# A change to a kernel

A Trainium2 kernel in raw Bass. Each change is traced through the code before it is run; then its result is given, and at the end why.

## The inputs

From the reference program:

~~~python
D_MODEL = 1024
BATCH = 1
SEQ = 256
DEPTH = 1
ATTN_HEAD_DIM = 64
ATTN_HEADS = D_MODEL // ATTN_HEAD_DIM
ATTN_KV_HEADS = ATTN_HEADS // 4
ATTN_GROUP = ATTN_HEADS // ATTN_KV_HEADS
WINDOW = 128
MLSTM_HEADS = 8
MLSTM_V_DIM = D_MODEL // MLSTM_HEADS
MLSTM_QK_DIM = MLSTM_V_DIM // 2
MLSTM_CHUNK = 64
CONV_WIDTH = 4
GATE_SOFTCAP = 15.0
D_FF = ((8 * D_MODEL // 3 + 127) // 128) * 128
FFN_RESIDUAL_WEIGHT = 0.5
NORM_EPS = 1e-6
SZ_AQ = ATTN_HEADS * ATTN_HEAD_DIM
SZ_AK = ATTN_KV_HEADS * ATTN_HEAD_DIM
SZ_AV = ATTN_KV_HEADS * ATTN_HEAD_DIM
SZ_MQ = MLSTM_HEADS * MLSTM_QK_DIM
SZ_MK = MLSTM_HEADS * MLSTM_QK_DIM
SZ_MV = MLSTM_HEADS * MLSTM_V_DIM
SZ_MO = MLSTM_HEADS * MLSTM_V_DIM
SZ_MI = MLSTM_HEADS
SZ_MF = MLSTM_HEADS
SZ_GATES = 2 * D_MODEL
F_OFFSET = SPLIT_POINTS[7]
IN_WIDTH = SPLIT_POINTS[8] + SZ_GATES
MEM_TOKENS = 256
EPS = 1e-6
GLA_HEADS = 4
GLA_DK = 64
GLA_DV = 128
GLA_GATE_RANK = 16
GLA_GATE_NORM = 16.0
GLA_CHUNK = 64
MLA_HEADS = 8
MLA_V = 64
def setup_inputs(seed=0):
    out = dict(first_inputs(seed))
    for name, value in second_inputs(seed + 1).items():
        if name != "x":
            out[name + "_2"] = value
    return out
def setup_inputs(seed=0):
    import zlib
    import numpy as np
    out = dict(_drawn_inputs(seed))
    spreads = {}
    factors = {'attn_sinks': 7.427,
     'mlstm_head_norm': 2.941,
     'norm_mix_2': 3.087,
     'gla_gate_b_2': 2.87,
     'gla_out_norm_2': 7.546,
     'mla_q_a_norm_2': 8.0,
     'mla_kv_a_norm_2': 8.0,
     'mla_q_norm_2': 8.0,
     'mla_k_norm_2': 8.0,
     'norm_xa_2': 8.0,
     'norm_mem_2': 8.0,
     'xa_q_norm_2': 8.0,
     'xa_k_norm_2': 8.0,
     'norm_ffn_2': 13.47,
     'ffn_conv_b_2': 18.749}
    for name, (base, spread) in spreads.items():
        noise = np.random.default_rng([zlib.crc32(name.encode()), seed]).standard_normal(out[name].shape)
        drawn = base * np.exp(spread * noise) if base else spread * noise
        out[name] = __import__('jax').numpy.asarray(drawn.astype(out[name].dtype))
    for name, factor in factors.items():
        out[name] = (out[name] * factor).astype(out[name].dtype)
    return out
~~~

## The kernel

This version passes the check below. Parts that the changes do not touch are left out, as marked.

~~~python
import numpy as np
import concourse.bass as bass
from concourse import mybir
from contextlib import ExitStack
P = 128
T = 256
TB = T // P
D = 1024
DC = D // P
FF = 2816
FC = FF // P
FP = FC // 2
SLAB = 11 * 256
VEC_LOADS, SMALL_LOADS = 27, 11
GW = 256 + 16
# ... lines 16 to 22 left out
V_FFN1, V_MIX, V_FFN2, V_FINAL, V_MIX2, V_XA, V_MEM, V_FFN3 = 0, 8, 16, 24, 32, 40, 48, 56
# ... lines 24 to 35 left out
def first_numbers():
    slab, acc, s, n = {}, {}, 0, 0
# ... lines 38 to 76 left out
WIDE = ("n3", "n8")
# ... lines 78 to 94 left out
def build(nc, A, consts, out):
    f32, f32r, i32 = mybir.dt.float32, mybir.dt.float32r, mybir.dt.int32
    ALU, ACT = mybir.AluOpType, mybir.ActivationFunctionType
    MUL, ADD, SUB, MAX, MIN = ALU.mult, ALU.add, ALU.subtract, ALU.max, ALU.min
    SLAB0, ACC0, SLABS = first_numbers()
    ctx = ExitStack()
    with ctx:
        def sb(name, shape, dt=f32, scope=ctx):
            return scope.enter_context(nc.sbuf_tensor(name, shape, dt))
        sems = {}
        def S(name):
            name = SHARED.get(name, (name, 0))[0]
            if name not in sems:
                sems[name] = ctx.enter_context(nc.semaphore("s_" + name))
            return sems[name]
        def signal(name, count):
# ... lines 111 to 118 stand in the diff
        sq = sb("sq", [P, 4, 512])
        cst = sb("cst", [P, C_ALL])
        vec = sb("vec", [P, 256])
        std = sb("std", [P, 512])
        rstd = sb("rstd", [P, 512])
        bav = sb("bav", [P, 256])
        with ExitStack() as sc:
            bmv = sb("bmv", [P, 1024], scope=sc)
        with ExitStack() as sc:
            xkt = sb("xkt", [P, 2, 512], scope=sc)
        with ExitStack() as sc:
            stt_ = sb("stt_", [P, 3, 2, P], scope=sc)
# ... lines 131 to 188 left out
        with ExitStack() as sc:
            xraw = sb("xraw", [P, TB, D], scope=sc)
        with ExitStack() as sc:
            sigo = sb("sigo", [P, 8, T], scope=sc)
            gate = sb("gate", [P, 16, T], scope=sc)
# ... lines 194 to 216 left out
                mgs = sb("mgs", [P, 512], scope=s2)
            with ExitStack() as s2:
                ch = sb("ch", [P, DC, T], f32r, scope=s2)
                cl = sb("cl", [P, DC, T], f32r, scope=s2)
# ... lines 221 to 228 stand in the diff
                gpad = sb("gpad", [P, 2, T + 2], scope=s2)
                gcv = sb("gcv", [P, 512], scope=s2)
                vraw = sb("vraw", [P, 2, P], scope=s2)
            with ExitStack() as s2:
                memraw = sb("memraw", [P, TB, D], scope=s2)
        with ExitStack() as sc:
# ... lines 235 to 239 left out
            prob2 = sb("prob2", [P, 2, 4, T], scope=sc)
            probT2 = sb("probT2", [P, 2, 512], scope=sc)
            ketok = sb("ketok", [P, TB, 256], scope=sc)
            sog = sb("sog", [P, TB, 512], scope=sc)
            xkf = sb("xkf", [P, 4, T], scope=sc)
# ... lines 245 to 253 left out
                att = sb("att", [P, 2, 512], scope=s1)
                dec = sb("dec", [P, 8], scope=s1)
            with ExitStack() as s1:
                mh = sb("mh", [P, DC, T], f32r, scope=s1)
                ml = sb("ml", [P, DC, T], f32r, scope=s1)
# ... lines 259 to 266 stand in the diff
        def col(n, lo=0, hi=P):
            return vec[lo:hi, n:n + 1]
        def pairs(t, j):
            return t[:, 2 * j:2 * j + 2, :].rearrange("p c t -> p (c t)")
        def rpair(t, j):
            return t[:, :, :].rearrange("p c t -> p (c t)")[:, bass.ds(j * 512, 512)]
        def f(ap):
            return ap.bitcast(f32)
# ... lines 275 to 277 left out
        X_BANKS = (Q[1], Q[2], Q[3], Q[5])
# ... lines 279 to 285 left out
        xtok = ytok
# ... lines 287 to 300 left out
        def lo_ready(eng, s, i, half):
            eng.wait_ge(*signal("w_lo", 2 * s + half + 1 + 4 * i))
        def slab_used(eng, s, i=0, half=1):
            eng.wait_ge(*signal("w_used", 2 * s + half + 1 + 4 * i))
        def acc_freed(eng, n, i=0):
            eng.wait_ge(*signal(f"acc_free{n % 2}", n // 2 + 1 + i))
        def free_sem(n):
            return S(f"acc_free{n % 2}")
        def halves(nk):
            return (0, (nk + 1) // 2), ((nk + 1) // 2, nk)
# ... lines 311 to 322 left out
        VALUES = SLAB0["wkv"] + 1
# ... lines 324 to 340 left out
        def split_hi(act, s, i=0, only=None):
# ... lines 342 to 346 left out
            slot = s % 2
# ... lines 348 to 355 left out
            for half, (a, b) in enumerate(halves(nk)):
# ... lines 357 to 362 left out
                nc.scalar.activation(wh[:, slot, a * nw:b * nw], raw[:, slot, a * nw:b * nw],
                                     ACT.Copy).then_inc(S("w_hi"), 1)
        def split_lo(dve, s, i=0, only=None):
            if s >= SLABS:
                return
            slot = s % 2
# ... lines 369 to 375 left out
            for half, (a, b) in enumerate(halves(nk)):
                if only is not None and half != only:
                    continue
                dve.wait_ge(*signal("w_hi", 2 * s + half + 1 + 4 * i))
                nc.vector.tensor_tensor(wl[:, slot, a * nw:b * nw], raw[:, slot, a * nw:b * nw],
                                        f(wh[:, slot, a * nw:b * nw]), SUB).then_inc(S("w_lo"), 1)
        block = ctx.enter_context(nc.Block())
        @block.sync
        def _(sp):
# ... lines 385 to 454 left out
            def feed_forward(up, down, gate_w, up_w, down_w):
# ... lines 456 to 458 left out
                if s0 == 0:
                    for half in range(2):
                        sp.dma_start(raw[:, 1, half * 1024:(half + 1) * 1024].rearrange("p (k c) -> p k c", k=4),
                                     u[:, 4 * half:4 * half + 4, 0:256]).then_inc(S("raw1" if half else "raw_second"), 16)
# ... lines 463 to 483 left out
            wide = raw[:, VALUES % 2, 0:8 * GW].rearrange("p (k c) -> p k c", k=8)
            sp.dma_start(wide[:, :, 0:256], win[:, :, I_AV:I_AV + 256]).then_inc(S(f"raw{VALUES % 2}"), 16)
            sp.dma_start(wide[:, :, 256:GW], win[:, :, I_MI:I_MI + 16]).then_inc(S("gates_in"), 16)
# ... lines 487 to 500 left out
            sp.dma_start(memraw[:, :, :], A["mem_2"][0].rearrange("(b p) c -> p b c", p=P)).then_inc(S("mem_in"), 16)
# ... lines 502 to 519 left out
            for q in range(3):
                c = slice(q * 256, (q + 1) * 256)
                acc_freed(sp, ACC0["f3d"] + q)
                sp.dma_start(rows_out[:, :, c], xtok[:, :, c]).then_inc(S("stored"), 16)
            for b in range(TB):
                sp.wait_ge(*signal("res", b + 1))
                sp.dma_start(rows_out[:, b, 768:D], xtok[:, b, 768:D]).then_inc(S("stored"), 16)
            sp.wait_ge(*signal("stored", 16 * 5))
        @block.tensor
        def _(pe):
            mm = nc.tensor.matmul
# ... lines 531 to 561 left out
            def norm_everywhere(st):
                pe.wait_ge(*signal(st + "_hs", 1))
                mm(Q[0][:, 0:T], ones, sq[:, 0, 0:T], start=True, stop=True).then_inc(S(st + "_ss"), 1)
            def norm_spread(st):
                pe.wait_ge(*signal(st + "_rc", 1))
                last = 4 if st == "n5" else 2
# ... lines 568 to 587 left out
            def product(s, i, nk, n, xh, xl, k0=0, first=True, last=True, tokens=False,
                        before=None, width=P, part=None, used=(1, 1), nw=256, c0=0, narrow=None, high=None, own=False):
                o, slot = L[n % 2], s % 2
                for half, (ka, kb) in enumerate(halves(nk)):
                    if part is not None and half != part:
                        continue
                    if before is not first_slab:
                        lo_ready(pe, s, i, half)
                    sweeps = ((0, 1, 2),) if high is None else ((0, 2), (1,))
                    for sweep, k in [(sweep, k) for sweep in sweeps for k in range(ka, kb)]:
                        if sweep == (0, 2):
                            high(k)
                        elif before is not None:
                            before(k)
                        if own and k == 0:
                            mm(o[0:32, 0:T], wh[:, slot, c0:c0 + 32], xh[:, k0, :], start=True, stop=True, skip_group_check=True)
                        if narrow is not None and narrow[0] == k:
                            mm(narrow[1][0:32, 0:T], wh[:, slot, k * nw + c0:k * nw + c0 + 32], xh[:, k0 + k, :],
                               start=True, stop=True, skip_group_check=True)
                        for m in range(2):
                            rows = P if m == 0 else width
                            dst = o[0:rows, m * T:(m + 1) * T]
                            st = first and k == 0 and m == 0 and sweep[0] == 0
                            en_ = last and k == nk - 1 and m == 1 and sweep == sweeps[-1]
                            if tokens:
                                c = slice(k * 256, (k + 1) * 256)
                                t = slice(m * P, (m + 1) * P)
                                xa, xb = xh[:, k0 + k, t], xl[:, k0 + k, t]
                                three = ((xa, wh[:, slot, c]), (xb, wh[:, slot, c]), (xa, wl[:, slot, c]))
                            else:
                                c = slice(k * nw + c0 + m * P, k * nw + c0 + m * P + rows)
                                xa, xb = xh[:, k0 + k, :], xl[:, k0 + k, :]
                                three = ((wh[:, slot, c], xa), (wh[:, slot, c], xb), (wl[:, slot, c], xa))
                            for q in sweep:
                                a, b = three[q]
# ... lines 623 to 628 stand in the diff
                product(s, 0, 8, n, xh, xl, before=first_slab if st == "n1" else normed_input(st),
                        high=high_input(st) if st == "n8" else None)
                if st == "n1":
                    product(s + 1, 0, 8, n + 1, xh, xl, before=lambda k: k == 4 and norm_spread(st))
                    return
                if st in WIDE:
                    open_acc(n + 1)
                    product(s + 1, 0, 8, n + 1, xh, xl, before=lambda k: k == 1 and (st == "n8" and rows_of_x(), norm_everywhere(st)))
# ... lines 637 to 639 left out
                if extra is not None:
                    product(s + 1, 0, 8, n + 1, xh, xl, before=lambda k: (late(st)(k), extra(k)))
                else:
                    product(s + 1, 0, 8, n + 1, xh, xl, before=late(st))
            def by_pairs(name, st, xh, xl):
                s, n = SLAB0[name], ACC0[name]
                for k in range(4):
                    open_acc(n + k)
# ... lines 648 to 654 stand in the diff
                        lo_ready(pe, s + r, 0, half)
                        order = [(k, m) for k in range(ka, kb) for m in range(2)]
                        if r + half == 2:
                            order = [(k, m) for m in range(2) for k in range(ka, kb)]
                        for k, m in order:
                            c, t = slice(k * 256, (k + 1) * 256), slice(m * P, (m + 1) * P)
                            xa, xb = hh[:, 11 * r + k, t], hl[:, 11 * r + k, t]
                            for q, (a, b) in enumerate(((xa, wh[:, slot, c]), (xb, wh[:, slot, c]), (xa, wl[:, slot, c]))):
                                ins = mm(banks[m][:, 0:T], a, b, start=r + k + q == 0, stop=r == 1 and k == 10 and q == 2,
                                         skip_group_check=True)
                            if r == 1 and (k, m) == (10, 0):
                                ins.then_inc(S("first_rows"), 1)
                        ins.then_inc(S("w_used"), 1)
            def feed_forward(up, down, st, between=None, tokens=False):
                s, n = SLAB0[up], ACC0[up]
                opening(up, st, ah, al)
                for r in range(2):
                    pe.wait_ge(free_sem(n + r), (n + r - 2) // 2 + 2)
                    product(s + r, 1, 8, n + r, ah, al, narrow=(2, Q[5 if st == "n8" else 4]) if r == 0 else None)
                with pe.Fori(2, FP) as i:
                    for r in range(2):
                        pe.wait_ge(free_sem(n + r), (n + r - 2) // 2 + 1 + i)
                        product(s + r, i, 8, n + r, ah, al)
                s, n = SLAB0[down], ACC0[down]
                for q in range(4):
                    open_acc(n + q)
                    if tokens and q == 3:
                        last_columns(s + 6, n + 3)
                        break
# ... lines 684 to 691 stand in the diff
                def do_scores(u):
                    if u >= 1:
                        pe.wait_ge(*signal(st + "_mx", 4 * u))
                    for hh_ in range(4):
                        q, k = scores(u, hh_)
                        w = k.shape[1]
                        ins = mm(Q[hh_ % 2][:, (hh_ // 2) * 256:(hh_ // 2) * 256 + w], q, k,
                                 start=True, stop=True, skip_group_check=True)
# ... lines 700 to 709 left out
                def do_outputs(u):
# ... lines 711 to 714 left out
                    for lo, hi, o0, hs in outputs:
                        for b in range(units[u]):
# ... lines 717 to 719 left out
                            ins = mm(bank[lo:hi, o0:o0 + P * len(hs)], v, x, start=b == 0 and o0 == 0,
                                     stop=b == units[u] - 1, skip_group_check=True)
                    ins.then_inc(S(st + "_pv"), 1)
                return do_scores, do_transposes, do_outputs
            def turning(n):
                for _ in range(n):
                    mm(Q[0][:, 0:P], stmp[:, 0, 0:P], stmp[:, 0, 0:P], start=True, stop=True, skip_group_check=True)
# ... lines 727 to 731 left out
            def transpose_in(src, st, banks, pieces=range(4)):
                for j in pieces:
                    for c in range(2):
                        for b in range(TB):
                            o = (c * TB + b) * P
                            k = 2 * j + c
                            ins = nc.tensor.transpose(banks[j][:, o:o + P], src[:, b, k * P:(k + 1) * P], ident)
                    ins.then_inc(S(st), 1)
# ... lines 740 to 762 left out
            banks, slot = (L[(n + 1) % 2], Q[5]), VALUES % 2
            for half, (ka, kb) in enumerate(halves(8)):
# ... lines 765 to 772 left out
                ins.then_inc(S("w_used"), 1)
# ... lines 774 to 815 left out
            def m_numerators(g):
# ... lines 817 to 819 left out
                for n, h in enumerate(M_HEADS[g]):
                    first, second = numer(g, 0)[:, n, :], numer(g, 1)[:, n, :]
# ... lines 822 to 825 left out
            def mlstm_hooks(m):
# ... lines 827 to 829 left out
                return {0: lambda k: k == 3 and gate_rows(),
# ... lines 831 to 833 left out
                        19: lambda k: (k == 2 and m_numerators(1), k == 5 and m_numerators(2))}.get(m)
            s, n = SLAB0["wmqk"], ACC0["wmqk"]
            pe.wait_ge(*signal("keys", 1))
            for m in range(MIX):
# ... lines 838 to 847 left out
                product(s + m, 0, 8, n + m, ah, al, tokens=4 <= m < 8, before=mlstm_hooks(m))
            def attention_projection(k):
                open_acc(ACC0["pa"] + k)
                product(SLAB0["pa"] + k, 0, 8, ACC0["pa"] + k, eh, el, before=normed_input("at") if k == 0 else None, own=k in (0, 2))
# ... lines 852 to 861 left out
            m_transposes()
            attention_projection(2)
            attention_projection(3)
            by_pairs("pm", "mo", bh, bl)
            by_pairs("wo", "mg", ch, cl)
# ... lines 867 to 873 stand in the diff
                for b in range(TB):
                    mm(Q[1][:, b:b + 1], sq[:, 2, b * P:(b + 1) * P], ones[:, 0:1], start=b == 0, stop=True,
                       skip_group_check=True)
                pe.wait_ge(*signal("kpe", 1))
                for b in range(TB):
# ... lines 879 to 881 left out
            def query_sums():
                pe.wait_ge(*signal("kv_rd", 1))
                acc_freed(pe, ACC0["w2"] + 1)
                for c in range(2):
                    for b in range(TB):
                        ins = mm(Q[1][:, 2 + b:3 + b], sq[:, 3, c * T + b * P:c * T + (b + 1) * P], ones[:, 0:1],
                                 start=c + b == 0, stop=c == 1, skip_group_check=True)
                ins.then_inc(S("qs_ps"), 1)
            def gate_logits():
                acc_freed(pe, ACC0["w2"])
                for c in range(2):
                    ins = mm(Q[0][:, c * T:(c + 1) * T], w2g[0:16, c * P:(c + 1) * P], alr,
                             start=c == 0, stop=True, skip_group_check=True)
# ... lines 895 to 903 left out
            product(s, 0, 8, n, ah, al, before=normed_input("n5"), high=high_input("n5"), width=64)
            open_acc(n + 1)
            product(s + 1, 0, 8, n + 1, ah, al, before=latent_hook)
# ... lines 907 to 909 left out
            pe.wait_ge(*signal("mem_lo", 4))
            lo_ready(pe, s, 0, 1)
            for j in range(4):
# ... lines 913 to 918 left out
                else:
                    ins.then_inc(S("w_used"), 2)
# ... lines 921 to 924 left out
            for j in range(4):
# ... lines 926 to 936 left out
                else:
                    ins.then_inc(S("w_used"), 2)
# ... lines 939 to 1146 left out
        def _(act):
# ... lines 1148 to 1180 left out
            def stage_loop(name, nslabs, evac, st=None):
                s, n = SLAB0[name], ACC0[name]
                def body(i, last):
                    for r in range(2):
                        if last and r == 1:
# ... lines 1186 to 1188 left out
                        if st is not None and isinstance(i, int) and i == 0 and r == 1:
                            norm_root(st)
                        if evac is not None:
                            slab_used(act, s + r, i)
                            evac(i, r)
                looped(act, nslabs // 2, body, peel=st is not None and nslabs > 2)
            def feed_forward(up, down, st, conv=False, part=None, between=None):
                s, n = SLAB0[up], ACC0[up]
                def body(i, last):
                    if last:
# ... lines 1199 to 1201 left out
                    if isinstance(i, int) and i == 0 and st != "n1":
# ... lines 1203 to 1208 left out
                        A_(sil[:, :], sil[:, :], ACT.Silu).then_inc(S(up + "_si"), 1)
                    if last:
                        split_hi(act, s + 2 * i + 3)
                    else:
                        split_hi(act, s + 3, i)
                    acc_freed(act, n + 1, i)
                    A_(rpair(hh, i), hid[:, :], ACT.Copy).then_inc(S(up + "_hh"), 1)
                if st != "n1":
                    split_hi(act, s + 1)
                looped(act, FP, body, peel=True)
                s = SLAB0[down]
                for q in range(4):
                    if q > 0:
                        split_hi(act, s + 2 * q + 1)
                        if part is not None:
                            part(q - 1)
                    if between is not None:
                        between(q)
                    split_hi(act, s + 2 * q + 2)
                if st == "n3":
                    split_hi(act, s + 9, only=0)
                if part is not None:
                    part(3)
            def attention(st, units, prob, probT, sinks=False):
                def exps(u):
                    for h in range(4):
                        act.wait_ge(*signal(st + "_mx", 4 * u + h + 1))
                        w = units[u] * P
                        A_(prob[:, u % 2, h, 0:w], prob[:, u % 2, h, 0:w], ACT.Exp, bias=rmx[:, u % 2, h:h + 1],
                           scale=-1.0, accum_out=rsm[:, u % 2, h:h + 1]).then_inc(S(st + "_ex"), 1)
# ... lines 1239 to 1241 left out
                def transposed(u):
# ... lines 1243 to 1245 left out
                    for b in range(units[u]):
                        ins = A_(probT[:, b, :], Q[2 + b][:, :], ACT.Copy)
# ... lines 1248 to 1250 left out
            def first_load(ka, kb, sem):
                act.dma_start(raw[:, 0, ka * 256:kb * 256].rearrange("p (k c) -> p k c", k=kb - ka),
                              gate1[:, ka:kb, 0:256]).then_inc(S(sem), 16)
            def first_split(ka, kb, sem):
                A_(wh[:, 0, ka * 256:kb * 256], raw[:, 0, ka * 256:kb * 256], ACT.Copy).then_inc(S(sem), 1)
# ... lines 1256 to 1264 left out
            def first_hi(j):
                act.wait_ge(*signal("x_ps", j + 1))
                for c in range(2):
                    ins = A_(ah[:, 2 * j + c, :], X_BANKS[j][:, c * T:(c + 1) * T], ACT.Copy, scale=col(V_FFN1 + 2 * j + c))
# ... lines 1269 to 1280 left out
            A_(wh[:, 1, 0:1024], raw[:, 1, 0:1024], ACT.Copy).then_inc(S("w_hi"), 1)
            split_hi(act, 1, only=1)
            for b in range(TB):
                if b:
                    act.wait_ge(*signal("x_sq", b))
                A_(stmp[:, :, :].rearrange("p a t -> p (a t)"), xraw[:, b, :], ACT.Square, scale=1.0 / 32,
                   accum_out=vv[:, b:b + 1]).then_inc(S("x_sq"), 1)
            act.wait_ge(*signal("x_sq", 2))
            act.wait_ge(*signal("roots", 1))
            act.wait_ge(*signal("first_eps", 1))
            A_(root[:, 0:2], vv[:, 0:2], ACT.Sqrt, bias=vv[:, 2:3]).then_inc(S("n1_sd"), 1)
            win = A["w_in"][0].rearrange("(k p) c -> p k c", p=P)
            win2 = A["w_in_2"][0].rearrange("(k p) c -> p k c", p=P)
            def copies_and_sines(q):
                if q == 0:
                    for j in range(4):
                        A_(pairs(xT, j), X_BANKS[j][:, :], ACT.Copy).then_inc(S("x_ok"), 1)
                if q != 3:
                    return
                act.wait_ge(*signal("angles", 1))
                for half in range(2):
                    c = slice(16 * half, 16 * half + 16)
                    A_(cosT[:, :, c], quarter[:, :, :], ACT.Sin)
                    ins = A_(sinT[:, :, c], ang[:, :, :], ACT.Sin, scale=1.0 if half else -1.0)
                ins.then_inc(S("sines"), 1)
# ... lines 1306 to 1308 left out
            feed_forward("f1u", "f1d", "n1", between=copies_and_sines, part=lambda j: norm_part("n2", V_MIX, with_gains, j))
            stage_loop("wq", 4, None, st="n2")
            stage_loop("wkv", 2, None)
            def sigmoid(m):
                name, v, dst, k = ("wmo", V_BMO, sigo, m - 8) if m < 12 else ("wg", V_BG, gate, m - 12)
                acc_freed(act, ACC0[name] + k)
                for half in range(2):
                    c = 2 * k + half
                    ins = A_(dst[:, c, :], stmp[:, k % 2, half * T:(half + 1) * T], ACT.Sigmoid, bias=col(v + c))
                ins.then_inc(S("sig"), 1)
            def m_weights(g):
                act.wait_ge(*signal("m_D", g + 1))
                v = w0[:, 4 * g:4 * g + 4, :]
                A_(v, v, ACT.Exp, scale=-1.0)
                v = w1[:, 4 * g:4 * g + 4, :]
                A_(v, v, ACT.Exp, scale=-1.0).then_inc(S("m_w"), 1)
# ... lines 1325 to 1332 left out
            for m in range(MIX):
# ... lines 1334 to 1343 left out
                if m == 1:
# ... lines 1345 to 1347 left out
                    A_(ti[:, T:512], Q[5][0:8, T:512], ACT.Tanh, bias=bif[:, 3:4], scale=1.0 / 15).then_inc(S("if_use"), 1)
                    act.wait_ge(*signal("if_use", 1))
                    A_(lse[:, :], ti[:, T:512], ACT.Exp, scale=-15.0).then_inc(S("m_e"), 1)
# ... lines 1351 to 1360 left out
                elif m == 17:
                    act.wait_ge(*signal("at_yo", 8))
                    for j in range(4):
                        A_(pairs(eh, j), pairs(aq, j), ACT.Copy).then_inc(S("at_hi"), 1)
# ... lines 1365 to 1372 left out
            A_(ssm[:, :, :], ssm[:, :, :], ACT.Sqrt, scale=1.0 / P).then_inc(S("m_sd"), 1)
            split_hi(act, s + 2)
            split_hi(act, s + 3)
            for j in range(4):
                act.wait_ge(*signal("mo_y", j + 1))
                A_(pairs(bh, j), pairs(xn, j), ACT.Copy).then_inc(S("mo_hi"), 1)
            split_hi(act, s + 4)
            s = SLAB0["pm"]
            for k in range(4):
                split_hi(act, s + k + 1)
                act.wait_ge(*signal("mg", k + 1))
                A_(pairs(ch, k), mgs[:, :], ACT.Copy).then_inc(S("mg_hi"), 1)
            updating("wo", lambda j: norm_part("n3", V_FFN2, from_accs("wo"), j))
            def memory_hi(q):
                if q == 0:
                    act.wait_ge(*signal("mem_in", 16))
                    for b in range(TB):
                        if b:
                            act.wait_ge(*signal("mem_sq", b))
                        A_(stmp[:, :, :].rearrange("p a t -> p (a t)"), memraw[:, b, :], ACT.Square, scale=1.0 / 32,
                           accum_out=ms7[:, b:b + 1]).then_inc(S("mem_sq"), 1)
                elif q < 3:
# ... lines 1395 to 1401 stand in the diff
            split_hi(act, s + 1, only=1)
            slab_used(act, s)
            A_(cqh[:, 2, :], L[n % 2][:, 0:T], ACT.Copy, scale=col(V_KVA))
            act.wait_ge(*signal("n5_ps", 3))
            A_(sq[:, 2, 0:T], L[n % 2][:, 0:T], ACT.Square, scale=P ** -0.5).then_inc(S("la_sq"), 1)
# ... lines 1407 to 1419 left out
            for c in range(2):
                A_(cqh[:, c, :], L[n % 2][:, c * T:(c + 1) * T], ACT.Copy, scale=col(V_QA + c))
            A_(sq[:, 3, :], L[n % 2][:, :], ACT.Square, scale=1.0 / 16).then_inc(S("lq_sq"), 1)
# ... lines 1423 to 1429 left out
            def query_squares(j):
# ... lines 1431 to 1434 left out
                A_(qsq[:, j, 0:384], L[(ACC0["uq"] + j) % 2][:, 0:384], ACT.Square).then_inc(S("q_sq"), 1)
            def values_in(j):
                b, g = j % 2, j // 2
                A_(by_head(vm[:, b, g * 256:(g + 1) * 256], 4), by_head(Q[2 + j][:, :], 4)[:, :, 64:P], ACT.Copy,
                   scale=akv[:, b:b + 1]).then_inc(S("vm"), 1)
# ... lines 1440 to 1449 left out
            def token_out(name, k, dst, scale, func=ACT.Copy):
# ... lines 1451 to 1454 left out
                ins.then_inc(free_sem(n), 1)
            def ml_exps(u):
                w = (u % 2 + 1) * P
                for h in range(4):
                    act.wait_ge(*signal("ml_mx", 4 * u + h + 1))
                    A_(prob2[:, u % 2, h, 0:w], prob2[:, u % 2, h, 0:w], ACT.Exp, bias=rmx[:, u % 2, h:h + 1],
                       scale=-1.0, accum_out=rsm[:, u % 2, h:h + 1]).then_inc(S("ml_ex"), 1)
# ... lines 1462 to 1483 left out
            A_(rk[:, :, :], ssk[:, :, :], ACT.Sqrt, bias=eps, scale=1.0 / 96).then_inc(S("k_sd"), 1)
# ... lines 1485 to 1488 left out
            A_(lg[:, :], lg[:, :], ACT.Exp, scale=-1.0).then_inc(S("gl_l"), 1)
# ... lines 1490 to 1500 left out
            A_(lg[:, :], cum[:, :], ACT.Exp, scale=1.0 / 16).then_inc(S("gl_e"), 1)
            act.wait_ge(*signal("gl_e", 1))
            act.wait_ge(*signal("gl_d", 1))
            A_(cum[:, :], cum[:, :], ACT.Exp, scale=-1.0 / 16).then_inc(S("gl_e"), 1)
            A_(zg[:, :], zg[:, :], ACT.Exp, scale=-1.0 / 16).then_inc(S("gl_e"), 1)
# ... lines 1506 to 1514 left out
            A_(ketok[:, :, :].rearrange("p b c -> p (b c)"), Q[5][:, :], ACT.Copy).then_inc(S("gl_ketok"), 1)
# ... lines 1516 to 1537 left out
            def xk_in(r, bank):
                act.wait_ge(*signal("xk_T", r + 1))
                A_(pairs(xkf, r), bank[:, :], ACT.Copy, scale=col(V_XK)).then_inc(S("xk_in"), 1)
# ... lines 1541 to 1572 left out
            def xq_squares(r):
# ... lines 1574 to 1577 left out
                A_(sq[:, 2 + r, :], L[n % 2][:, :], ACT.Square).then_inc(free_sem(n), 1)
            def xa_exps(u):
                for h in range(4):
                    act.wait_ge(*signal("xa_mx", 4 * u + h + 1))
                    A_(prob2[:, u, h, :], prob2[:, u, h, :], ACT.Exp, bias=rmx[:, u, h:h + 1],
                       scale=-1.0, accum_out=rsm[:, u, h:h + 1]).then_inc(S("xa_ex"), 1)
# ... lines 1584 to 1604 left out
            for j in range(2):
                act.wait_ge(*signal("xa_pv", j + 1))
                A_(pairs(mh, j), Q[j][:, :], ACT.Copy).then_inc(S("xo_hi"), 1)
# ... lines 1608 to 1614 left out
            def rows_in(q):
                if q == 0:
                    for k in range(2):
                        act.wait_ge(*signal("res_ps", 2 * k + 1))
                        A_(xtok[:, k, 0:512], Q[1 + 2 * k][:, :], ACT.Copy).then_inc(S("rows_a"), 1)
            feed_forward("f3u", "f3d", "n8", conv=True, between=rows_in)
        @block.vector
        def _(dve):
            V = nc.vector
            steps = [0]
            def link(ins, n=1):
                ins.then_inc(S("dve_step"), 1)
                steps[0] += 1
                dve.wait_ge(*signal("dve_step", steps[0]))
# ... lines 1629 to 1671 left out
            def feed_forward(up, down, st, conv=False, low=None, between=None):
                s, n = SLAB0[up], ACC0[up]
                def body(i, last):
# ... lines 1675 to 1682 left out
                    V.tensor_tensor(gdst, two_t(L[n % 2][:, :]), factor, MUL).then_inc(free_sem(n), 1)
# ... lines 1684 to 1698 left out
                    if last:
                        split_lo(dve, s + 2 * i + 2)
                    elif not isinstance(i, int) or i > 0:
# ... lines 1702 to 1704 left out
                    V.tensor_tensor(hid[:, :], L[(n + 1) % 2][:, :], sil[:, :], MUL).then_inc(free_sem(n + 1), 1)
                    if last:
# ... lines 1707 to 1710 left out
                    V.tensor_tensor(rpair(hl, i), hid[:, :], f(rpair(hh, i)), SUB).then_inc(S(up + "_hl"), 1)
# ... lines 1712 to 1714 left out
                for q in range(4):
# ... lines 1716 to 1718 left out
                    if st == "n3" and q == 3:
                        split_lo(dve, s + 9, only=0)
                    if conv:
                        rows_added(q)
                    else:
# ... lines 1724 to 1730 stand in the diff
                    if between is not None:
                        between(q)
                if low is not None:
# ... lines 1734 to 1740 stand in the diff
                        V.tensor_copy(xtok[:, k, 512:D], Q[2 + 2 * k][:, :]).then_inc(S("rows_d"), 1)
                    dve.wait_ge(*signal("rows_a", 2))
# ... lines 1743 to 1756 stand in the diff
                    V.tensor_tensor(rpair(xT, i * 2 + r), L[(n + r) % 2][:, :], rpair(xT, i * 2 + r), ADD)\
                        .then_inc(free_sem(n + r), 1)
                return evac
            def attention(st, units, prob, scale, mask, yout, sink=None):
                def maxima(u):
# ... lines 1762 to 1765 left out
                    for h in range(4):
                        V.tensor_tensor_reduce(out=prob[:, u % 2, h, 0:w], in0=Q[h % 2][:, (h // 2) * 256:(h // 2) * 256 + w],
                                               in1=mask(units[u]), scale=-scale, scalar=sink(u, h) if sink else 3.0e38,
                                               op0=ADD, op1=MIN, accum_out=rmx[:, u % 2, h:h + 1]).then_inc(S(st + "_mx"), 1)
                    if sink:
                        dve.wait_ge(*signal(st + "_mx", 4 * u + 4))
                        g = u // 2
                        V.tensor_tensor(rs2[:, u % 2, :], rmx[:, u % 2, :], nsink[:, 4 * g:4 * g + 4], SUB)\
                            .then_inc(S(st + "_sk"), 1)
                def divide(u):
                    w = units[u] * P
                    dve.wait_ge(*signal(st + "_ex", 4 * u + 4))
                    if sink:
                        dve.wait_ge(*signal(st + "_se", u + 1))
                        link(V.tensor_tensor(rsm[:, u % 2, :], rsm[:, u % 2, :], rs2[:, u % 2, :], ADD))
                    link(V.reciprocal(rin[:, u % 2, :], rsm[:, u % 2, :]))
# ... lines 1782 to 1793 left out
            def first_low(j):
# ... lines 1795 to 1798 left out
                ins.then_inc(S("n1_lo"), 1)
            def first_rest(ka, kb, made, sem, count=1):
                c = slice(ka * 256, kb * 256)
                dve.wait_ge(*signal(made, count))
                V.tensor_tensor(wl[:, 0, c], raw[:, 0, c], f(wh[:, 0, c]), SUB).then_inc(S(sem), 1)
# ... lines 1804 to 1843 left out
            def scaled_out(name, k, dst):
                slab_used(dve, SLAB0[name] + k)
                V.tensor_tensor(dst, two_t(L[(ACC0[name] + k) % 2][:, :]), factor, MUL).then_inc(free_sem(ACC0[name] + k), 1)
# ... lines 1847 to 1877 left out
            banks = (L[(n + 1) % 2], Q[5])
# ... lines 1879 to 1882 left out
            ins.then_inc(free_sem(n + 1), 1)
# ... lines 1884 to 1892 left out
            def values_out(k):
# ... lines 1894 to 1898 left out
                ins.then_inc(free_sem(ACC0["wmv"] + k), 1)
# ... lines 1900 to 1904 left out
            def conv(c):
                part = std[:, (c % 2) * T:(c % 2 + 1) * T]
# ... lines 1907 to 1914 left out
            def m_gates():
# ... lines 1916 to 1922 left out
                V.tensor_tensor(gm[:, :], Gc[:, :], Mx[:, :], SUB).then_inc(S("m_gm"), 1)
# ... lines 1924 to 1997 left out
            def attention_out(k):
                slab_used(dve, SLAB0["pa"] + k)
                V.tensor_tensor(pairs(gate, k), L[(ACC0["pa"] + k) % 2][:, :], pairs(gate, k), MUL)\
                    .then_inc(free_sem(ACC0["pa"] + k), 1)
# ... lines 2002 to 2004 left out
            link(V.scalar_tensor_tensor(dcol[:, :, :], dcol[:, :, :], P * EPS, dcol[:, :, :], MUL, MUL))
# ... lines 2006 to 2013 left out
            lows("mo", xn, bh, bl, 4)
# ... lines 2015 to 2019 left out
            for k in range(4):
# ... lines 2021 to 2023 left out
                V.tensor_tensor(mgb[:, :], L[n % 2][:, :], pairs(gate, 4 + k), MUL).then_inc(free_sem(n), 1)
                acc_freed(dve, n)
                V.tensor_tensor(mgs[:, :], mgb[:, :], pairs(gate, k), ADD).then_inc(S("mg"), 1)
                dve.wait_ge(*signal("mg_hi", k + 1))
                V.tensor_tensor(pairs(cl, k), mgs[:, :], f(pairs(ch, k)), SUB).then_inc(S("mg_lo"), 1)
            updating("wo", add_to_x("wo", SLAB0["wo"], ACC0["wo"]), lambda j: norm_low("n3", V_FFN2, j))
            def memory_lo(q):
                if q == 0:
                    dve.wait_ge(*signal("mem_sq", 2))
                    V.tensor_scalar(e7[:, :], ms7[:, 0:2], EPS, EPS, ADD, MUL).then_inc(S("e7"), 1)
                elif q < 3:
                    for j in (2 * q - 2, 2 * q - 1):
# ... lines 2036 to 2042 stand in the diff
            split_lo(dve, s + 1, only=1)
            slab_used(dve, s)
            dve.wait_ge(*signal("la_sq", 1))
            V.tensor_copy(kr[32:64, :], L[n % 2][32:64, T:512]).then_inc(S("kpe"), 1)
            V.scalar_tensor_tensor(cql[:, 2, :], L[n % 2][:, 0:T], col(V_KVA), f(cqh[:, 2, :]), MUL, SUB).then_inc(S("la_lo"), 1)
            split_lo(dve, s + 2)
            dve.wait_ge(*signal("n5_ss", 1))
            link(V.tensor_scalar(vv[:, 2:4], Q[0][:, T:T + 2], EPS, None, ADD))
# ... lines 2051 to 2068 left out
            link(V.tensor_tensor(ktmp[:, :, 16:32], kpt[:, :, 0:16], sinT[:, :, 16:32], MUL))
            link(V.tensor_tensor(kpt[:, :, :], kpt[:, :, :], cosT[:, :, :], MUL))
            link(V.tensor_tensor(kpt[:, :, :], kpt[:, :, :], ktmp[:, :, :], ADD))
# ... lines 2072 to 2075 left out
            V.tensor_tensor(alr, L[n % 2][0:16, T:512], rstd[0:16, 0:T], MUL).then_inc(free_sem(n), 1)
# ... lines 2077 to 2085 left out
            ins.then_inc(free_sem(n), 1)
# ... lines 2087 to 2099 left out
            def query_in(j):
                b, g, n = j % 2, j // 2, ACC0["uq"] + j
                dve.wait_ge(*signal("q_sq", j + 1))
                V.tensor_tensor(by_head(qt[:, b, g * 384:(g + 1) * 384], 4), by_head(L[n % 2][:, 0:384], 4),
                                gq96[:, :].rearrange("p (a e) -> p a e", a=1).broadcast_to([P, 4, 96]), MUL).then_inc(free_sem(n), 1)
# ... lines 2105 to 2238 left out
            def xk_out(r):
                n = ACC0["xk"] + r
                slab_used(dve, SLAB0["xk"] + r)
                V.tensor_copy(xkt[:, r, :], L[n % 2][:, :]).then_inc(free_sem(n), 1)
# ... lines 2243 to 2253 left out
            ins.then_inc(free_sem(n0 + 1), 1)
# ... lines 2255 to 2258 left out
            V.tensor_tensor(qd[:, :, :], two_t(L[n0 % 2][:, :]), two_t(lg[:, :]), MUL).then_inc(free_sem(n0 + 2), 1)
# ... lines 2260 to 2309 left out
            def xq_in(r):
                n = ACC0["xq"] + r
                slab_used(dve, SLAB0["xq"] + r)
                V.tensor_scalar(pairs(xqt, r), L[n % 2][:, :], col(V_XQ), None, MUL).then_inc(S("xq_y"), 1)
# ... lines 2314 to 2345 left out
            def xo_low(j):
                dve.wait_ge(*signal("xo_hi", j + 1))
                V.tensor_tensor(pairs(ml, j), Q[j][:, :], f(pairs(mh, j)), SUB).then_inc(S("xo_lo"), 1)
            def xo_added(k):
                n = ACC0["xo"] + k
                slab_used(dve, SLAB0["xo"] + k // 2, half=k % 2)
                V.tensor_tensor(pairs(xT, k), L[n % 2][:, :], pairs(xT, k), ADD).then_inc(free_sem(n), 1)
# ... lines 2353 to 2369 left out
        def _(pool):
            G = nc.gpsimd
            def norm_pairs(st):
                for j in range(1, 4):
# ... lines 2374 to 2379 left out
                    if st == "n5":
# ... lines 2381 to 2384 left out
                        G.tensor_tensor(pairs(xn, 0), pairs(xn, 0), pairs(xn, j), ADD).then_inc(S("n5_ps2"), 1)
# ... lines 2386 to 2456 left out
~~~

## The check

Each version is built for the chip and then run in the instruction-level simulator with its race detector on. The run must end, and the outputs must be finite and agree with the reference within bounds. A version can fail by a data race, a semaphore race, a deadlock, NaN or inf, wrong values, a read of memory that it has not written, or a refusal by the build. The simulator fills memory that was never written with NaN and refuses most reads of bytes that still belong to an earlier tile. The race detector takes semaphore waits and drains, with what follows from them, as order. Queue order serves between TensorE's matmuls and transposes, except in the row-tile case below; on another engine it does not order a compute instruction's write after an earlier compute instruction's read, whatever the distance. It also counts as data races, when nothing orders them, two engines on one PSUM bank and 32-partition quadrant, reads included; two matmuls from different row tiles of one tiling mode into one bank and quadrant; and two Pool instructions in which different Q7 cores both read or both write the same 16 partitions, the cores being counted from each operand's start partition. A wait on an engine's compute instruction covers its earlier compute instructions. Most reads of SBUF or PSUM bytes last written under another tensor's name are refused, padding included.

## Change 1, to the kernel above

~~~diff
--- before.py
+++ after.py
@@ -111,8 +111,8 @@
             return S(name), SHARED.get(name, (name, 0))[1] + count
         raw = sb("raw", [P, 2, SLAB])
         half = sb("half", [P, 16])
-        wh = sb("wh", [P, 2, SLAB], f32r)
-        wl = sb("wl", [P, 2, SLAB], f32r)
+        w_both = sb("w_both", [P, 2, 2, SLAB], f32r)
+        wh, wl = w_both[:, 0], w_both[:, 1]
         rest = sb("rest", [P, 16])
         xT = sb("xT", [P, DC, T])
         xn = sb("xn", [P, DC, T])
@@ -221,8 +221,8 @@
         mo = sb("mo", [P, DC, T], f32r)
         mlo = sb("mlo", [P, DC, T], f32r)
         with ExitStack() as sc:
-            hh = sb("hh", [P, FC, T], f32r, scope=sc)
-            hl = sb("hl", [P, FC, T], f32r, scope=sc)
+            h_both = sb("h_both", [P, 2, FC, T], f32r, scope=sc)
+            hh, hl = h_both[:, 0], h_both[:, 1]
             sil = sb("sil", [P, 512], scope=sc)
             hid = sb("hid", [P, 512], scope=sc)
             with ExitStack() as s2:
@@ -259,8 +259,12 @@
                 xqt = sb("xqt", [P, 4, T], scope=s1)
                 xv = sb("xv", [P, TB, 512], scope=s1)
                 probT3 = sb("probT3", [P, 2, 512], scope=s1)
-        L = [ctx.enter_context(nc.psum_tensor(f"acc{i}", [P, 512], f32)) for i in range(2)]
-        Q = [ctx.enter_context(nc.psum_tensor(f"part{i}", [P, 512], f32)) for i in range(6)]
+        two_accs, two_sides, two_more = (ctx.enter_context(nc.psum_tensor(n, [P, 1024], f32)) for n in ("acc", "part0", "part1"))
+        L = [two_accs[:, i * 512:(i + 1) * 512] for i in range(2)]
+        Q = [two_sides[:, 0:512], two_more[:, 0:512], two_more[:, 512:1024]]
+        Q += [ctx.enter_context(nc.psum_tensor(f"part{i}", [P, 512], f32)) for i in (3, 4)]
+        Q.append(two_sides[:, 512:1024])
+        DOWN = (two_sides, two_accs, two_sides, two_more)
         ident = cst[:, C_ID:C_ID + P]
         ones = cst[:, C_ONE:C_ONE + P]
         eps = cst[:, C_EPS:C_EPS + 1]
@@ -623,6 +627,27 @@
                                 ins = mm(dst, a, b, start=st and q == 0, stop=en_ and q == sweep[-1], skip_group_check=True)
                     if used[half]:
                         ins.then_inc(S("w_used"), used[half])
+            def paired_product(s, banks, k0, tokens, kick=None):
+                slot = s % 2
+                for half, (ka, kb) in enumerate(halves(11)):
+                    lo_ready(pe, s, 0, half)
+                    for k in range(ka, kb):
+                        if kick is not None and kick[0] == k:
+                            mm(kick[1][0:32, 0:T], wh[:, slot, k * 256:k * 256 + 32], hh[:, k0 + k, :],
+                               start=True, stop=True, skip_group_check=True)
+                        for m in range(2):
+                            o = banks[:, m * 512:(m + 1) * 512]
+                            if tokens:
+                                c, t = slice(k * 256, (k + 1) * 256), slice(m * P, (m + 1) * P)
+                                wide = hh[:, k0 + k, t], w_both[:, :, slot, c]
+                                rest = hl[:, k0 + k, t], wh[:, slot, c]
+                            else:
+                                c = slice(k * 256 + m * P, k * 256 + (m + 1) * P)
+                                wide = wh[:, slot, c], h_both[:, :, k0 + k, :]
+                                rest = wl[:, slot, c], hh[:, k0 + k, :]
+                            mm(o.rearrange("p (a t) -> p a t", a=2), *wide, start=k0 + k == 0, stop=False, skip_group_check=True)
+                            ins = mm(o[:, 0:T], *rest, start=False, stop=k0 + k == FC - 1, skip_group_check=True)
+                    ins.then_inc(S("w_used"), 1)
             def opening(name, st, xh, xl, extra=None):
                 s, n = SLAB0[name], ACC0[name]
                 open_acc(n)
@@ -648,7 +673,7 @@
                     product(s + k, 0, 8, n + k, xh, xl, before=normed_input(st) if k == 0 else None,
                             narrow=(3, Q[5]) if (name, k) == ("pm", 0) else None)
             def last_columns(s, n):
-                banks = (L[n % 2], Q[5])
+                banks = (L[n % 2], Q[1])
                 for r in range(2):
                     slot = (s + r) % 2
                     for half, (ka, kb) in enumerate(halves(11)):
@@ -684,8 +709,10 @@
                     for r in range(2):
                         if q == 0:
                             pe.wait_ge(*signal(up + "_hl", FP if r else 6))
-                        product(s + 2 * q + r, 0, 11, n + q, hh, hl, k0=11 * r, first=r == 0, last=r == 1, tokens=tokens,
-                                narrow=(1, Q[0]) if (st, q, r) in (("n1", 0, 1), ("n3", 1, 0)) else None)
+                        if (st, q, r) == ("n3", 3, 0):
+                            pe.wait_ge(*signal("mem_lo", 2))
+                        paired_product(s + 2 * q + r, DOWN[q], 11 * r, tokens,
+                                       kick={("n1", 0, 1): (1, Q[3]), ("n3", 1, 0): (0, L[0])}.get((st, q, r)))
                         if between is not None:
                             between(q, r)
             def attention(st, units, scores, prob, probT, values, outputs):
@@ -867,7 +894,7 @@
             def memory_in(q, r):
                 if (q, r) == (0, 1):
                     pe.wait_ge(*signal("mem_in", 16))
-                    transpose_in(memraw, "mem_ps", Q[2:6])
+                    transpose_in(memraw, "mem_ps", Q[1:5])
             feed_forward("f2u", "f2d", "n3", between=memory_in)
             def key_sums():
                 pe.wait_ge(*signal("la_sq", 1))
@@ -1395,7 +1422,7 @@
                     for j in (2 * q - 2, 2 * q - 1):
                         act.wait_ge(*signal("mem_ps", j + 1))
                         for c in range(2):
-                            ins = A_(mo[:, 2 * j + c, :], Q[2 + j][:, c * T:(c + 1) * T], ACT.Copy, scale=col(V_MEM + 2 * j + c))
+                            ins = A_(mo[:, 2 * j + c, :], Q[1 + j][:, c * T:(c + 1) * T], ACT.Copy, scale=col(V_MEM + 2 * j + c))
                         ins.then_inc(S("mem_hi"), 1)
             feed_forward("f2u", "f2d", "n3", part=lambda j: norm_part("n5", V_MIX2, from_accs("f2d"), j), between=memory_hi)
             s, n = SLAB0["w2"], ACC0["w2"]
@@ -1724,7 +1751,9 @@
                         if st == "n1":
                             dve.wait_ge(*signal("x_ok", q + 1))
                         slab_used(dve, s + 2 * q + 1)
-                        V.scalar_tensor_tensor(pairs(xT, q), L[(n + q) % 2][:, :], 0.5, pairs(xT, q),
+                        side = DOWN[q][:, :].rearrange("p (m a t) -> p m a t", m=2, a=2)
+                        link(V.scalar_tensor_tensor(xT[:, 2 * q:2 * q + 2, :], side[:, :, 1, :], 0.5, xT[:, 2 * q:2 * q + 2, :], MUL, ADD))
+                        V.scalar_tensor_tensor(xT[:, 2 * q:2 * q + 2, :], side[:, :, 0, :], 0.5, xT[:, 2 * q:2 * q + 2, :],
                                                MUL, ADD).then_inc(free_sem(n + q), 1)
                     if low is not None and q > 0:
                         low(q - 1)
@@ -1734,7 +1763,7 @@
                     low(3)
             def rows_added(q):
                 s, n, c = SLAB0["f3d"] + 2 * q + 1, ACC0["f3d"] + q, slice(q * 256, (q + 1) * 256)
-                acc = L[n % 2][:, :].rearrange("p (b c) -> p b c", b=TB)
+                side = DOWN[q][:, :].rearrange("p (b a c) -> p b a c", b=TB, a=2)
                 if q == 0:
                     for k in range(2):
                         dve.wait_ge(*signal("res_ps", 2 * k + 2))
@@ -1743,14 +1772,15 @@
                     dve.wait_ge(*signal("rows_d", 2))
                 if q < 3:
                     slab_used(dve, s)
-                    V.tensor_tensor(xtok[:, :, c], acc, xtok[:, :, c], ADD).then_inc(free_sem(n), 1)
+                    link(V.tensor_tensor(xtok[:, :, c], side[:, :, 1, :], xtok[:, :, c], ADD))
+                    V.tensor_tensor(xtok[:, :, c], side[:, :, 0, :], xtok[:, :, c], ADD).then_inc(free_sem(n), 1)
                     return
                 for b in range(TB):
                     if b == 0:
                         dve.wait_ge(*signal("first_rows", 1))
                     else:
                         slab_used(dve, s)
-                    V.tensor_tensor(xtok[:, b, c], (L[n % 2], Q[5])[b][:, 0:T], xtok[:, b, c], ADD).then_inc(S("res"), 1)
+                    V.tensor_tensor(xtok[:, b, c], (L[n % 2], Q[1])[b][:, 0:T], xtok[:, b, c], ADD).then_inc(S("res"), 1)
             def add_to_x(name, s, n):
                 def evac(i, r):
                     slab_used(dve, s + r, i)
@@ -2036,7 +2066,7 @@
                         dve.wait_ge(*signal("mem_hi", j + 1))
                         for c in range(2):
                             k = 2 * j + c
-                            ins = V.scalar_tensor_tensor(mlo[:, k, :], Q[2 + j][:, c * T:(c + 1) * T], col(V_MEM + k), f(mo[:, k, :]), MUL, SUB)
+                            ins = V.scalar_tensor_tensor(mlo[:, k, :], Q[1 + j][:, c * T:(c + 1) * T], col(V_MEM + k), f(mo[:, k, :]), MUL, SUB)
                         ins.then_inc(S("mem_lo"), 1)
             feed_forward("f2u", "f2d", "n3", low=lambda j: norm_low("n5", V_MIX2, j), between=memory_lo)
             s, n = SLAB0["w2"], ACC0["w2"]
~~~

### Trace

1. Hunks in order.
 - `wh`, `wl` become views of `w_both [P,2,2,SLAB]` (dim 1 selects hi/lo, dim 2 the slot).
 - `hh`, `hl` become views of `h_both [P,2,FC,T]`.
 - PSUM: three [P,1024] tensors (acc, part0, part1) plus part3 and part4. L0/L1 = acc halves; Q0 and Q5 = part0 halves; Q1 and Q2 = part1 halves; `DOWN` lists the pairs by q.
 - New `paired_product`, a four-bank down projection with 512-column matmuls.
 - `last_columns`: second bank Q5 becomes Q1.
 - `feed_forward` on the tensor queue calls `paired_product`, with kicks and a `mem_lo` wait at ("n3",3,0).
 - `memory_in` banks Q[2:6] become Q[1:5]; both readers move to Q[1+j].
 - Vector evacuation: two adds per quarter, with a `link` between; `rows_added` likewise; the last columns read Q1.

2. Space. `wh` and `wl` were each 2·2816·4 = 22528 bytes per partition, and `w_both` is 45056, the same sum. `hh`+`hl` are likewise unchanged: 2·22·256·4 = 45056. PSUM: 3·4096 + 2·2048 = 16384 bytes, exactly the 16 KiB of a partition. Allocation in the order acc, part0, part1, part3, part4 fills banks 0-7 with every 512-column half on one bank.

3. Do the views keep their old uses? `wh[:, slot, a*nw:b*nw]` on `w_both[:, 0]` (shape [P,2,SLAB]) is valid slicing. `hh[:, k0+k, :]` and `rpair(hh, i)` act on [P,FC,T]: `t[:, :, :].rearrange("p c t -> p (c t)")` merges contiguous dims. `L[n % 2][:, :]` on an AP slice works. `Q[1:5]` is a list slice of length 4: Q1, Q2, Q3, Q4. `X_BANKS = (Q[1], Q[2], Q[3], Q[5])` are four distinct banks still. `Fori` offsets with `bass.ds` apply to an AP here, and `f(wh[...])` bitcasts an AP in either case. This closes.

4. Operands of the wide matmul. Non-token: stationary `wh[:, slot, c]` [P,128]; moving `h_both[:, :, k0+k, :]` [P,2,256], which is 512 columns with step FC·T = 5632 elements. Output `o.rearrange("p (a t) -> p a t", a=2)` is one bank, 512 fp32. Tokens: stationary `hh[:, k0+k, t]`; moving `w_both[:, :, slot, c]` [P,2,256], step 2·2816 = 5632. The Trainium skill's PSUM page allows 512 fp32 columns per matmul, within one bank. All rows are 128, so there is one row tile.

5. Algebra. Non-token: columns 0:T get wh·hh, columns T:512 get wh·hl; then wl·hh is added to 0:T. The sum of both halves is the old three terms. Tokens: a=0 is hh·wh, a=1 is hh·wl, and hl·wh is added on 0:T. The same three. Start on k0+k==0 only, for each m on its own bank, so clearing one bank does not touch the other. `rest` with start=False accumulates on set bits. The wide matmul carries stop=False even at k=21 for columns T:512; the final stop falls only on 0:T. `skip_group_check=True` is passed, and the skill says `last_mm` has no effect on hardware.

6. Evacuation shape. `side = DOWN[q][:, :].rearrange("p (m a t) -> p m a t", m=2, a=2)`; `side[:, :, 1, :]` is [P,2,256], steps 512 and 1. The output `xT[:, 2q:2q+2, :]` is [P,2,256]. One PSUM tensor input, one SBUF input: legal. m is the chunk 2q+m in non-token mode: c = k·256+m·128. In tokens, m is the token block b and the columns are 256 wide: `xtok[:, :, c]` [P,2,256]. The order is right. DOWN[0] = (Q0,Q5), DOWN[1] = (L0,L1), DOWN[2] = (Q0,Q5), DOWN[3] = (Q1,Q2). The first add is linked, so the second read-modify-write is ordered after it. For n1 the `x_ok` wait stays in front.

7. q=0 writes Q0 and Q5; `open_acc(n)` waits for the freeing of the accumulator n-2, which is two before. Who read Q0/Q5 earlier? Q0 holds the norm sum, `mm(Q[0][:, 0:T], ones, sq...)`, read by the root; this is long before the end of the up loop. Q5 is kicked at `narrow=(2, Q[5 ...])` for n8, a write by the same queue. Closed.
 q=1 writes L0 and L1 both. `open_acc(n+1)` waits for the freeing of n+1-2 = n-1, the last up slab r=1 (L of parity 1). L of parity 0 was freed by n-2, awaited by `open_acc(n)` at q=0. Both are covered, as the DVE signals are awaited before q=1. Yet at q=1 for n3 the kick writes L0, before k=0's start matmul; same bank, same queue, after the same waits.
 q=2 writes Q0/Q5, last read by the vector evacuation of q=0; `open_acc(n+2)` waits for the free of n, incremented by the second add. Closed.
 q=3 writes Q1/Q2; `open_acc(n+3)` waits for n+1. Other users of Q1/Q2: in n1, `X_BANKS` read by the ScalarE copies `x_ok`. Do those precede? The vector evacuation of q waits `x_ok >= q+1`; the free of n+1 follows x_ok 2. But x_ok(1) = Q1 and x_ok(2) = Q2: `pairs(xT, j), X_BANKS[j]` with j=0 → Q1, j=1 → Q2. The evacuation of q=1 waits `x_ok` 2, so both reads are covered. Other X_BANKS readers (`first_hi`, the lows) precede the matmuls of the up projection that consume their results.

8. Q5 in n1: X_BANKS[3] = Q5 is read by ScalarE at x_ok 4, in `copies_and_sines(0)`. DOWN[0] = `two_sides` writes Q0 and Q5 at q=0 of n1. What orders the matmuls at q=0 m=1 (Q5) after the copy out of X_BANKS[3]? On ScalarE `looped(...)` ends, then at q=0 `between(0)` runs the four copies and only afterwards `split_hi(act, s+2)`. The copies come after the up loop in ScalarE order; `if between is not None: between(q)` is in the down loop, q=0. The tensor queue at q=0, r=0 waits `open_acc(n)`, `up_hl` 6, then FP at r=1, and `lo_ready(pe, s, 0, half)`. These need ScalarE only up to the up loop's `hh` and to `split_hi` of slabs s and s+1. In the loop body's last trip, `split_hi(act, s + 2 * i + 3)` with i = 10 gives up-slab 23, i.e. down slab 1 (up slabs number 22), before the last `hh` copy. So slabs 0 and 1 are split before the x_ok copies. Nothing among these waits requires x_ok.

9. Does the changed bank break data as well as order? Q5 held x columns 6 and 7 for xT. In the first matmul at q=0, k=0, m=1, start=True overwrites all 512 columns of Q5. The condition for it is `up_hl` ≥ 6 only, which the vector engine reaches near the sixth trip of eleven, plus `lo_ready` of the first down slab and the freed accumulator n-2. The x_ok copies start after ScalarE's last `hh` copy. The old kernel's q=0 wrote L and narrow Q0, not in X_BANKS, and the old use of Q5 in `last_columns` belongs to n8. Does `X_BANKS` appear in any hunk? No: it stays (Q1,Q2,Q3,Q5).

10. Could `open_acc(n)` or a left-out line carry the order? `open_acc` is left out, but its peer `acc_freed` waits on `acc_free`, whose increments come from vector reads of L; none follows x_ok before q=0's own evacuation. Vector waits `x_ok` q+1 after `slab_used` of the down, too late. The only unseen place is lines 684-709's neighbourhood and the `feed_forward` prologue, where the printed q loop has no x_ok wait.
 There is a second overlap: the kick ("n1",0,1) writes `Q[3]` = X_BANKS[2] rows 0:32, also read at x_ok 3. At r=1 k=1, PE has passed `up_hl` FP; the ScalarE copies, four of 512 columns, began after `hh` FP. By the ACTIVATE cost (186 + 0.833·512 ≈ 610 ns each) they take about 2.4 µs. Whether timing would hide them matters little, as no wait covers either.

11. Remaining places. The memory transposes in Q1-Q4 run at ("n3",0,1), before DOWN[3]; the q=3 wait `mem_lo` 2 covers the readers of Q1 and Q2 (j=0,1): `mem_lo` j+1 comes after `mem_hi` j+1. VectorE's `memory_lo(1)` handles j=0,1 before q=3. Closed, no cycle. `last_columns` at n8 writes Q1 after `rows_a` read Q1 (`Q[1 + 2*k]`); `rows_added(0)` waits `rows_a` 2 before its add and frees n, so `open_acc(n+3)` for n+1 follows. But DOWN[0] in n8 writes Q0/Q5, while rows are in Q1-Q4: clear.

12. Weighing. Arithmetic, shapes and later reuse hold. The fault is met in the first feed-forward: PE writes Q5 (and Q3) while ScalarE's x_ok copies have nothing ordering them before it. The overwrite may also make xT wrong, but the race detector reports the unordered access first. Forecast: a data race on PSUM at the first feed-forward's down projection.

Verdict before the run: it fails with a data race (chance of passing: 12 in 100).

### Result

The version failed with a data race.

~~~text
PsumBankConflict: PSUM bank conflict (core 0): Activation READ(part0) and the earlier PE WRITE(part0) both use PSUM bank 3, partitions 0-31, and nothing orders them: the earlier instruction is PE instruction #1108 and engine Activation is only synchronized with PE instructions through #1084.
Prior Instruction I-914 :  PE Matmult out=[dt.float32@part0_set+512:[[1024, 128], [1, 256]]] in=[dt.float32r@h_both_set+1280:[[11264, 128], [1, 256]], dt.float32r@w_both_set+7040:[[11264, 128], [1, 128]]] start_tensor_calc=False stop_tensor_calc=False tile_size=(128, 128) tile_position=(0, 0)  update:S[s_w_used]++1
Current Instruction I-6433 : ACT Activation out=[dt.float32@xT_set+1536:[[2048, 128], [1, 512]]] in=[dt.float32@part0_set+512:[[1024, 128], [1, 512]], 0, 1, 0] func=ActivationFunctionType.Copy  update:S[s_x_ok]++1
~~~

## Trying a fix

Step 8 found it. Bank 3 is the `Q[5]` half of `part0` (offset 512). PE #1108 is `paired_product`'s `rest` matmul at q=0, k=5, m=1. The Activation read writes `xT` at 1536, the fourth `x_ok` copy. Step 10's `Q[3]` kick has the same fault.

~~~diff
--- before.py
+++ after.py
@@ -710,4 +710,6 @@
                         if q == 0:
                             pe.wait_ge(*signal(up + "_hl", FP if r else 6))
+                            if st == "n1" and r == 0:
+                                pe.wait_ge(*signal("x_ok", 4))
                         if (st, q, r) == ("n3", 3, 0):
                             pe.wait_ge(*signal("mem_lo", 2))
~~~

Waiting for `x_ok` 4 before the first down product orders all four copies before the writes to `Q[5]`, and before the `Q[3]` kick. ScalarE needs no down matmul before those copies: slabs 0 and 1 are already split and `between(0)` precedes the split of `s + 2`, so no cycle appears. What remains is a second fault behind the first, most likely the memory transposes now using `Q[1]`, or its left-out readers. Chance of passing: 77 in 100.

The patched version passed the check.

The run confirms that the `x_ok` wait closes the reported race; the patched version was not run on a chip. It cures the fault by ordering the `Q[5]` and `Q[3]` writes behind the copies. It gives up the overlap of those copies with the first down matmuls, and nothing of the change. The wait could also stand before the first m=1 matmul. The memory transposes, which the forecast suspected partly on left-out lines, brought no failure.

## Why change 1 failed

The rule, in the check and the Trainium skill's PSUM page, is that two engines on one bank and quadrant need order, reads included. Before the change, the first feed-forward's down projection wrote the `L` banks and a narrow product in `Q[0]`, none of them in `X_BANKS`, so the tensor queue needed no wait on the copies. After it, `DOWN[0]` put the q=0, m=1 product in `Q[5]`, and the kick went to `Q[3]`.

On a chip. Harm is possible: besides a `PSUM_COLLISION`, the start=True matmul can overwrite x before it is copied.

The trace in hindsight. Step 8 decided it, with step 9: no printed wait of the tensor queue at q=0 requires `x_ok`. Step 7 is false where it ends its Q0/Q5 check with "Closed": Q5 is also X_BANKS[3], which step 8 corrects. Step 1 is false in "four-bank down projection": each call writes two banks, apart from the kick. Step 10's second overlap, the kick into Q[3], follows from the code; the patched version keeps that kick, and the same wait orders it. Steps 7 and 10 rest partly on `open_acc`, whose lines are left out; the message's "nothing orders them" settles that it did not order the copies against the q=0 matmuls. Step 10 is false in "The only unseen place": lines 684 to 691 stand in the diff and the start of the tensor queue's `feed_forward` is printed, while `open_acc` is unseen. Its statement that `acc_free` rises from vector reads of L is too broad, since ScalarE's `xq_squares` also raises it, but that comes long after the first feed-forward. Step 10 is also false in "Vector waits `x_ok` q+1 after `slab_used` of the down": in the printed evacuation the `x_ok` wait stands before `slab_used`. That changes nothing here, since no printed wait of the tensor queue before the q=0 matmuls depends on it.

To carry over. When a change retargets a matmul output to other PSUM banks, list every alias of each new bank (here `X_BANKS`) and check that every access to it by another engine is ordered against the new writes, directly or through other waits, including readers that the diff leaves alone.
